# A change to a kernel

A Trainium2 kernel in Tile. Each change is traced through the code before it is run; then its result is given, and at the end why.

## The reference

~~~python
import math
import jax, jax.numpy as jnp
from jax import lax
import numpy as np
D_MODEL = 1024
BATCH = 1
SEQ = 1024
DEPTH = 2
GRID_W = 64
NUM_MIXERS = 2
HEAD_DIM = 64
MIX_WIDTH = D_MODEL
A_HEADS = MIX_WIDTH // HEAD_DIM
A_WIN_ROWS = 8
A_WIN_COLS = 16
B_Q_HEADS = MIX_WIDTH // HEAD_DIM
B_KV_HEADS = 4
B_QBLK = 128
ROPE_THETA = 10000.0
ROPE_SECTION = HEAD_DIM // 2
PLE_DIM = 256
NORM_EPS = 1e-6
kernel_name = "hybrid_natten_gqa_axial_rope_encoder"
def rms_norm(x, g):
    xf = x.astype(jnp.float32)
    y = xf * lax.rsqrt(jnp.mean(xf * xf, axis=-1, keepdims=True) + NORM_EPS)
    return (y * g.astype(jnp.float32)).astype(x.dtype)
def _na_indices(rows):
    win_r = min(A_WIN_ROWS, rows)
    win_c = A_WIN_COLS
    r = np.arange(rows)
    c = np.arange(GRID_W)
    rs = np.clip(r - win_r // 2, 0, rows - win_r)
    cs = np.clip(c - win_c // 2, 0, GRID_W - win_c)
    key_r = rs[:, None] + np.arange(win_r)[None, :]
    key_c = cs[:, None] + np.arange(win_c)[None, :]
    idx = key_r[:, None, :, None] * GRID_W + key_c[None, :, None, :]
    idx = idx.reshape(rows, GRID_W, win_r * win_c).astype(np.int32)
    dr = (key_r - r[:, None] + (A_WIN_ROWS - 1)).astype(np.int32)
    dc = (key_c - c[:, None] + (A_WIN_COLS - 1)).astype(np.int32)
    return idx, dr, dc
def mixer_a(h, w_in, rpb, w_out):
    b, s, _ = h.shape
    rows = s // GRID_W
    idx_np, dr, dc = _na_indices(rows)
    nk = idx_np.shape[-1]
    proj = h @ w_in
    q, k, v, gate = jnp.split(proj, 4, axis=-1)
    to_heads = lambda t: t.reshape(b, s, A_HEADS, HEAD_DIM).transpose(0, 2, 1, 3)
    q, k, v = to_heads(q), to_heads(k), to_heads(v)
    bias = rpb[:, dr[:, None, :, None], dc[None, :, None, :]]
    bias = bias.reshape(A_HEADS, rows, GRID_W, nk).transpose(1, 0, 2, 3)
    q_blk = q.reshape(b, A_HEADS, rows, GRID_W, HEAD_DIM).transpose(2, 0, 1, 3, 4)
    idx = jnp.asarray(idx_np)
    scale = 1.0 / math.sqrt(HEAD_DIM)
    def row_block(args):
        qb, ib, bb = args
        flat = ib.reshape(-1)
        kg = jnp.take(k, flat, axis=2).reshape(b, A_HEADS, GRID_W, nk, HEAD_DIM)
        vg = jnp.take(v, flat, axis=2).reshape(b, A_HEADS, GRID_W, nk, HEAD_DIM)
        sc = jnp.einsum('bhqd,bhqnd->bhqn', qb, kg).astype(jnp.float32) * scale
        sc = sc + bb.astype(jnp.float32)[None]
        pr = jax.nn.softmax(sc, axis=-1).astype(vg.dtype)
        return jnp.einsum('bhqn,bhqnd->bhqd', pr, vg)
    o = lax.map(row_block, (q_blk, idx, bias))
    o = o.transpose(1, 0, 3, 2, 4).reshape(b, s, MIX_WIDTH)
    return (o * jax.nn.silu(gate)) @ w_out
def _axial_rope(seq):
    t = jnp.arange(seq)
    row = (t // GRID_W).astype(jnp.float32)
    col = (t % GRID_W).astype(jnp.float32)
    n_freq = ROPE_SECTION // 2
    inv = jnp.power(ROPE_THETA, -jnp.arange(n_freq, dtype=jnp.float32) * 2.0 / ROPE_SECTION)
    ang_r = row[:, None] * inv[None, :]
    ang_c = col[:, None] * inv[None, :]
    return jnp.cos(ang_r), jnp.sin(ang_r), jnp.cos(ang_c), jnp.sin(ang_c)
def _rotate(x, cos, sin):
    x1, x2 = jnp.split(x, 2, axis=-1)
    return jnp.concatenate([x1 * cos - x2 * sin, x2 * cos + x1 * sin], axis=-1)
def _apply_axial_rope(x, tabs):
    cos_r, sin_r, cos_c, sin_c = tabs
    xf = x.astype(jnp.float32)
    xr = _rotate(xf[..., :ROPE_SECTION], cos_r, sin_r)
    xc = _rotate(xf[..., ROPE_SECTION:], cos_c, sin_c)
    return jnp.concatenate([xr, xc], axis=-1).astype(x.dtype)
def mixer_b(h, w_in, q_norm_g, k_norm_g, w_out):
    b, s, _ = h.shape
    group = B_Q_HEADS // B_KV_HEADS
    kv_w = B_KV_HEADS * HEAD_DIM
    proj = h @ w_in
    q, k, v, gate = jnp.split(proj, [MIX_WIDTH, MIX_WIDTH + kv_w, MIX_WIDTH + 2 * kv_w], axis=-1)
    q = rms_norm(q.reshape(b, s, B_Q_HEADS, HEAD_DIM), q_norm_g).transpose(0, 2, 1, 3)
    k = rms_norm(k.reshape(b, s, B_KV_HEADS, HEAD_DIM), k_norm_g).transpose(0, 2, 1, 3)
    v = v.reshape(b, s, B_KV_HEADS, HEAD_DIM).transpose(0, 2, 1, 3)
    tabs = _axial_rope(s)
    q = _apply_axial_rope(q, tabs)
    k = _apply_axial_rope(k, tabs)
    nb = s // B_QBLK
    q_blk = q.reshape(b, B_KV_HEADS, group, nb, B_QBLK, HEAD_DIM).transpose(3, 0, 1, 2, 4, 5)
    scale = 1.0 / math.sqrt(HEAD_DIM)
    def q_block(qb):
        sc = jnp.einsum('bkgqd,bksd->bkgqs', qb, k).astype(jnp.float32) * scale
        pr = jax.nn.softmax(sc, axis=-1).astype(v.dtype)
        return jnp.einsum('bkgqs,bksd->bkgqd', pr, v)
    o = lax.map(q_block, q_blk)
    o = o.transpose(1, 0, 4, 2, 3, 5).reshape(b, s, MIX_WIDTH)
    return (o * jax.nn.silu(gate)) @ w_out
def setup_inputs(seed: int = 0) -> dict:
    key = jax.random.key(seed)
    ks = jax.random.split(key, 16)
    n_a = (DEPTH + NUM_MIXERS - 1) // NUM_MIXERS
    n_b = DEPTH // NUM_MIXERS
    kv_w = B_KV_HEADS * HEAD_DIM
    b_in_w = 2 * MIX_WIDTH + 2 * kv_w
    nrm = lambda k, shape, fan: jax.random.normal(k, shape, jnp.float32) * (fan ** -0.5)
    gain = lambda k, shape: 1.0 + 0.05 * jax.random.normal(k, shape, jnp.float32)
    return {
        "x": jax.random.normal(ks[0], (BATCH, SEQ, D_MODEL), jnp.float32),
        "p": jax.random.normal(ks[1], (DEPTH, BATCH, SEQ, PLE_DIM), jnp.float32),
        "norm_g": gain(ks[2], (DEPTH, D_MODEL)),
        "a_w_in": nrm(ks[3], (n_a, D_MODEL, 4 * MIX_WIDTH), D_MODEL),
        "a_rpb": 0.1 * jax.random.normal(ks[4], (n_a, A_HEADS, 2 * A_WIN_ROWS - 1, 2 * A_WIN_COLS - 1), jnp.float32),
        "a_w_out": nrm(ks[5], (n_a, MIX_WIDTH, D_MODEL), MIX_WIDTH),
        "b_w_in": nrm(ks[6], (n_b, D_MODEL, b_in_w), D_MODEL),
        "b_q_norm": gain(ks[7], (n_b, HEAD_DIM)),
        "b_k_norm": gain(ks[8], (n_b, HEAD_DIM)),
        "b_w_out": nrm(ks[9], (n_b, MIX_WIDTH, D_MODEL), MIX_WIDTH),
        "ple_norm_g": gain(ks[10], (DEPTH, D_MODEL)),
        "ple_w_gate": nrm(ks[11], (DEPTH, D_MODEL, D_MODEL), D_MODEL),
        "ple_w_proj": nrm(ks[12], (DEPTH, PLE_DIM, D_MODEL), PLE_DIM),
        "final_norm_g": gain(ks[13], (D_MODEL,)),
    }
def reference(x, p, norm_g, a_w_in, a_rpb, a_w_out, b_w_in, b_q_norm, b_k_norm,
              b_w_out, ple_norm_g, ple_w_gate, ple_w_proj, final_norm_g):
    for i in range(DEPTH):
        h = rms_norm(x, norm_g[i])
        j = i // NUM_MIXERS
        if i % NUM_MIXERS == 0:
            y = mixer_a(h, a_w_in[j], a_rpb[j], a_w_out[j])
        else:
            y = mixer_b(h, b_w_in[j], b_q_norm[j], b_k_norm[j], b_w_out[j])
        x = x + y
        g = jax.nn.sigmoid(rms_norm(x, ple_norm_g[i]) @ ple_w_gate[i])
        x = x + g * (p[i] @ ple_w_proj[i])
    return rms_norm(x, final_norm_g)
_drawn_inputs = setup_inputs
def setup_inputs(seed=0):
    import zlib
    import numpy as np
    out = dict(_drawn_inputs(seed))
    spreads = {}
    factors = {'norm_g': 7.064, 'a_rpb': 8.0, 'b_q_norm': 8.0, 'b_k_norm': 8.0, 'ple_norm_g': 122.44}
    for name, (base, spread) in spreads.items():
        noise = np.random.default_rng([zlib.crc32(name.encode()), seed]).standard_normal(out[name].shape)
        drawn = base * np.exp(spread * noise) if base else spread * noise
        out[name] = __import__('jax').numpy.asarray(drawn.astype(out[name].dtype))
    for name, factor in factors.items():
        out[name] = (out[name] * factor).astype(out[name].dtype)
    return out
~~~

## The kernel

This version passes the check below. Parts that the changes do not touch are left out, as marked.

~~~python
import math
from contextlib import ExitStack
import numpy as np
import concourse.bass as bass
import concourse.tile as tile
from concourse import mybir
from concourse._compat import with_exitstack
from concourse.masks import make_identity
F32 = mybir.dt.float32
F32R = mybir.dt.float32r
BF16 = mybir.dt.bfloat16
I32 = mybir.dt.int32
AF = mybir.ActivationFunctionType
ALU = mybir.AluOpType
AX = mybir.AxisListType
PSUM = bass.MemoryType.PSUM
DRAM = bass.MemoryType.DRAM
NT = 8
KC = 8
D = 1024
HD = 64
NH = 16
EPS = 1e-6
BIG = 1e30
POOL1 = 4
POOL2 = 4
# ... lines 27 to 32 stand in the diff
        names += [("av", q, u) for u in range(2)]
    names += [("aqk", h) for h in range(16)]
    names += [("ag", p) for p in range(8)]
    for g in range(4):
        names += [("bq", g, u) for u in range(2)]
    for i in range(2):
        names += [("bkv", i, u) for u in range(2)]
    names += [("bg", p) for p in range(8)]
    for l in range(2):
        for hf in range(2):
# ... lines 43 to 52 left out
def lay_out(inp):
    g = {k: np.asarray(v) for k, v in inp.items()}
    W = np.empty((len(UNIT), 128, 1024), np.float32)
    def put(keys, cols, per):
        blk = cols.reshape(cols.shape[0] // 128, 128, -1).transpose(1, 0, 2)
        for u, key in enumerate(keys):
            W[UNIT[key]] = blk[:, u * per:(u + 1) * per].reshape(128, -1)
# ... lines 60 to 66 left out
    bq, bk, bv, bg = bw[:, :1024], bw[:, 1024:1280], bw[:, 1280:1536], bw[:, 1536:]
# ... lines 68 to 77 left out
        for hf in range(2):
# ... lines 79 to 90 left out
    rs = np.clip(r - 4, 0, 8)
# ... lines 92 to 112 left out
def trunk(ctx, tc, x, wts, rpb, gains, hgains, mask, rope, out):
# ... lines 114 to 116 left out
    wp1 = ctx.enter_context(tc.tile_pool(name="wp1", bufs=POOL1))
# ... lines 118 to 129 left out
    class Weights:
        def __init__(self):
            self.q = []
            self.staged = 0
            self.split = 0
            self.st = {}
            self.live = {0: 0, 1: 0, 2: 0, 3: 0}
            self.cap = {0: 99, 1: POOL1, 2: 0, 3: 0}
            self.alloc = {1: lambda: [wp1.tile([128, 1024], F32R, name=f"w{c}1") for c in "hl"]}
            self.clock = 0
            self.tiles = {}
            self.hold = None
            self.free_ht = False
            self.age = 3
            self.lag = 3
            self.last = -9
# ... lines 146 to 160 left out
        def pump(self, force=False):
            self.clock += 1
            self.stage(force)
            if self.split >= self.staged:
                return
            key, pid = self.q[self.split]
            if self.live[pid] >= self.cap[pid] or not (force or self.clock - self.st[key][1] >= self.age):
                return
            s, _ = self.st.pop(key)
            if key[0] == "y":
                t = key[2]
                s = s[:, :896].rearrange("p (k c) -> p k c", c=128)
                act.activation(HTh[:, t, 0:7], s, AF.Copy)
                dve.tensor_tensor(HTl[:, t, 0:7], s, HTh[:, t, 0:7], ALU.subtract)
                self.tiles[key] = (None, None, 0)
            else:
                hi, lo = self.alloc[pid]()
                act.activation(hi, s, AF.Copy)
                pool.tensor_tensor(lo, s, hi, ALU.subtract)
                self.tiles[key] = (hi, lo, pid)
                self.live[pid] += 1
            self.split += 1
            self.last = self.clock
# ... lines 184 to 193 left out
    WQ = Weights()
    WQ.hold = ("bg", 0)
    q = WQ.q
    q += [(("av", 0, 0), 1), (("av", 0, 1), 1), (("aqk", 0), 1)]
    for h in range(16):
        if h % 2 == 0:
            q.append((("ag", h // 2), 1))
        if h < 15:
            q.append((("aqk", h + 1), 1))
# ... lines 203 to 214 left out
    q += [(("bkv", 0, 0), 1), (("bkv", 0, 1), 1), (("bq", 0, 0), 1), (("bq", 0, 1), 1), (("bg", 0), 1)]
    for gi in range(4):
        if gi > 0:
            q.append((("bg", 2 * gi), 1))
        if gi == 1:
            q += [(("bkv", 1, u), 1) for u in range(2)]
        if gi < 3:
# ... lines 222 to 249 stand in the diff
        spent = done = 0.0
# ... lines 251 to 257 stand in the diff
                d = dense.pop(0)
                d[0]()
                spent += d[1]
                if d[2]:
# ... lines 262 to 268 stand in the diff
        st = {}
        items = []
        for k0, k1 in chunks(KC, kstep):
            def f(k0=k0, k1=k1):
                if k0 == 0:
                    st["ps"] = alloc()
                wh, wl = WQ.get(key)
                rh = HTh[:, 4 * hf:4 * hf + 4]
                rl = HTl[:, 4 * hf:4 * hf + 4]
                for k in range(k0, k1):
                    c = slice(k * 128, (k + 1) * 128)
                    split3(st["ps"], wh[:, c], wl[:, c], rh[:, :, k, :], rl[:, :, k, :], k == 0, k == KC - 1)
                if k1 == KC:
                    if release:
                        WQ.done(*release)
                    evac(st["ps"])
            items.append((f, 650.0 * (k1 - k0), k1 == KC))
        return items
    def proj_N(keys, t, ncol, alloc, evac, release=(), kstep=4):
        st = {}
        items = []
        per = 1024 // ncol
        nk = per * len(keys)
        for k0, k1 in chunks(nk, kstep):
            def f(k0=k0, k1=k1):
                if k0 == 0:
                    st["ps"] = alloc()
                for k in range(k0, k1):
                    wh, wl = WQ.get(keys[k // per])
                    c = slice((k % per) * ncol, (k % per + 1) * ncol)
                    split3(st["ps"], HTh[:, t, k, :], HTl[:, t, k, :], wh[:, c], wl[:, c], k == 0, k == nk - 1)
                if k1 == nk:
                    if release:
                        WQ.done(*release)
                    evac(st["ps"])
            items.append((f, 3 * (ncol / 2.4 + 3) * (k1 - k0), k1 == nk))
        return items
# ... lines 306 to 311 left out
    def norms(sb, stat, n, xns, xts, gt, eng):
        wk = sb.tile([128, 8], F32, name="wkn", bufs=2)
        dve.tensor_scalar(stat[:, 2:2 + n], stat[:, 0:n], 1.0 / D, EPS, op0=ALU.mult, op1=ALU.add)
        rsqrt(stat[:, 4:4 + n], stat[:, 2:2 + n], wk)
        for i in range(n):
            r = stat[:, 4 + i:5 + i]
            if eng[i]:
                dve.scalar_tensor_tensor(xns[i], xts[i], r, gt, op0=ALU.mult, op1=ALU.mult)
            else:
                act.activation(xns[i], xts[i], AF.Copy, scale=r)
                pool.tensor_tensor(xns[i], xns[i], gt, ALU.mult)
    def to_ht(pt, t, xn, cs=(0, 1)):
        for c in cs:
# ... lines 325 to 327 left out
            act.activation(HTh[:, t, 4 * c:4 * c + 4], ps, AF.Copy)
            dve.tensor_tensor(HTl[:, t, 4 * c:4 * c + 4], ps, HTh[:, t, 4 * c:4 * c + 4], ALU.subtract)
    def head_end(sb, h, hf, rs, Ops, ylive, layer, gg):
        pair = h // 2
        b = (h % 2) * 64
        if h % 2 == 0:
            Y = sb.tile([128, 512], F32, name="Y", bufs=2)
            rb = sb.tile([128, 512], F32, name="rb", bufs=2)
            ylive[pair, hf] = (Y, rb)
        Y, rb = ylive[pair, hf]
        rinv = sb.tile([128, 4], F32, name="rinv", bufs=2)
        dve.reciprocal(rinv, rs)
# ... lines 340 to 348 stand in the diff
        del ylive[pair, hf]
        def fin_last():
            dve.tensor_tensor(Y, Y, G, ALU.mult)
            dve.tensor_tensor(Y, Y, rb, ALU.mult)
            y3 = Y.rearrange("p (t c) -> p t c", t=4)
            ts = slice(4 * hf, 4 * hf + 4)
            act.activation(HTh[:, ts, 7, :], y3, AF.Copy)
            dve.tensor_tensor(HTl[:, ts, 7, :], y3, HTh[:, ts, 7, :], ALU.subtract)
        def fin():
            pool.tensor_tensor(Y, Y, G, ALU.mult)
            pool.tensor_tensor(Y, Y, rb, ALU.mult)
            sync.dma_start(yD[layer][4 * hf:4 * hf + 4, :, pair, :].rearrange("t p c -> p t c"),
                           Y.rearrange("p (t c) -> p t c", t=4))
        return fin_last if pair == 7 else fin
    def gate_items(key, pair, hf, alloc, sb, gg):
        def evac(ps):
            th = sb.tile([128, 512], F32, name="th", bufs=2)
# ... lines 366 to 374 stand in the diff
        for hf in range(2):
            for t in range(NT):
                def f(hf=hf, t=t):
                    ps = alloc()
                    wh, wl = WQ.get(("pp", l, hf))
                    for u in range(2):
                        ph, pl = WQ.get(("pt", l, u))
                        c = slice(u * 512, (u + 1) * 512)
                        s = slice(t * 128, (t + 1) * 128)
                        split3(ps, ph[:, s], pl[:, s], wh[:, c], wl[:, c], u == 0, u == 1)
                    o = sb.tile([128, 512], F32, name="th", bufs=2)
                    act.activation(o, ps, AF.Copy)
                    act.dma_start(ppD[l][t, :, hf * 512:(hf + 1) * 512], o)
                    if t == NT - 1:
                        WQ.done(("pp", l, hf))
                        if hf == 1:
# ... lines 391 to 411 stand in the diff
            one = es.enter_context(tc.tile_pool(name="aone", bufs=1))
            pd = es.enter_context(tc.tile_pool(name="apd", bufs=2, space=PSUM))
            psS = es.enter_context(tc.tile_pool(name="aps", bufs=2, space=PSUM))
            psT = es.enter_context(tc.tile_pool(name="apt", bufs=2, space=PSUM))
            psO = es.enter_context(tc.tile_pool(name="apo", bufs=2, space=PSUM))
            V = one.tile([128, NT, 4, 128], F32R, name="V")
            PTh = one.tile([128, NT * 3, 128], F32R, name="PTh")
            PTl = one.tile([128, NT * 3, 128], F32R, name="PTl")
            MK = one.tile([128, 5, 128], F32, name="MK")
            def dalloc():
# ... lines 422 to 424 left out
            gg, ylive = {}, {}
            QS, KA, KB, TB, RS, SP, OP = {}, {}, {}, {}, {}, {}, {}
            later = Later()
            def v_items(qd, t):
                keys = [("av", qd, 0), ("av", qd, 1)]
                def evac(ps):
                    v = ps.rearrange("p (h d) -> p h d", h=4)
                    act.activation(V[:, t, :, 0:64], v, AF.Copy)
                    dve.tensor_tensor(V[:, t, :, 64:128], v, V[:, t, :, 0:64], ALU.subtract)
                return [d[0] for d in proj_N(keys, t, 256, valloc, evac, release=keys if t == NT - 1 else ())]
            def qk_evac(h, hf):
                def evac(ps):
# ... lines 437 to 441 left out
                    lo, hi = slice(0, 64), slice(64, 128)
# ... lines 443 to 465 left out
            def f_S(h, j):
                k0, k1 = near(j)
                n = (k1 - k0 + 1) * 128
                ps = psS.tile([128, 512], F32, name="s")
                qt = QS[h][:, j * 128:(j + 1) * 128]
                ks = slice(k0 * 128, (k1 + 1) * 128)
                mm(ps[:, :n], qt, KA[h][:, ks], True, False)
                mm(ps[:, :n], qt, KB[h][:, ks], False, True)
                if j == 0:
                    RS[h] = sb.tile([128, 8], F32, name="rs", bufs=3)
                    tb = TB[h][:, 2:5:2]
                elif j == NT - 1:
                    tb = TB[h][:, 0:3:2]
                else:
                    tb = TB[h][:, 1:4]
                sp = sb.tile([128, 384], F32, name="sp", bufs=3)
                mn = sb.tile([128, 1], F32, name="mn", bufs=3)
                dve.tensor_tensor_reduce(out=sp[:, :n].rearrange("p (k c) -> p k c", c=128),
                                         in0=ps[:, :n].rearrange("p (k c) -> p k c", c=128), in1=tb,
                                         scale=1.0, scalar=1e38, op0=ALU.add, op1=ALU.min, accum_out=mn)
                SP[h, j] = (sp, mn)
            def f_E(h, j):
                k0, k1 = near(j)
                n = (k1 - k0 + 1) * 128
                sp, mn = SP[h, j]
                act.activation(sp[:, :n], sp[:, :n], AF.Exp, bias=mn, scale=-1.0, accum_out=RS[h][:, j:j + 1])
# ... lines 492 to 523 left out
            with ExitStack() as e2:
                ini = e2.enter_context(tc.tile_pool(name="ini", bufs=1))
                X, ss, wk = {}, {}, {}
# ... lines 527 to 530 left out
                wk = ini.tile([128, 24], F32, name="wki")
                def load(t):
                    X[t] = ini.tile([128, D], F32, name="X", bufs=7)
# ... lines 534 to 539 left out
                def scale(t):
# ... lines 541 to 566 left out
                vs = [v_items(0, t) for t in range(NT)]
# ... lines 568 to 593 left out
            sb = es.enter_context(tc.tile_pool(name="asb", bufs=2))
            WQ.alloc[3] = lambda: [qkp.tile([128, 1024], F32R, name=n) for n in ("KA", "KB")]
# ... lines 596 to 601 left out
            steps = [(h, j) for h in range(NH) for j in range(NT)]
# ... lines 603 to 607 left out
            for h in range(NH):
                att = []
                for j in range(NT):
                    n = h * NT + j
                    def head(h=h, j=j):
                        later.tick()
                        if j == 1 and h + 1 < NH:
                            table(h + 1)
                    att.append((head, CA[0]))
                    att.append((lambda h=h, j=j: f_T(h, j), CA[1]))
                    if n + 1 < len(steps):
                        att.append((lambda n=n: f_E(*steps[n + 1]), CA[2]))
                    if n + 2 < len(steps):
                        att.append((lambda n=n: f_S(*steps[n + 2]), CA[3]))
                    if n >= 2:
                        att += av_and_v(*steps[n - 2])
                    if h == 14 and j == 7:
                        att.append((open3, 0.0))
                if h == NH - 1:
                    att += [(lambda: f_AV(NH - 1, NT - 2), CA[4]), (lambda: f_AV(NH - 1, NT - 1), CA[4])]
                dense = []
                if h < NH - 1:
                    dense += qk_items(h + 1)
                p = h // 2
                if h < 14:
                    dense += gate_items("ag", p, h % 2, dalloc, sb, gg)
                elif h == 14:
                    dense += gate_items("ag", 7, 0, dalloc, sb, gg) + gate_items("ag", 7, 1, dalloc, sb, gg)
                else:
# ... lines 637 to 647 stand in the diff
            sb = es.enter_context(tc.tile_pool(name="bsb", bufs=2))
            pd = es.enter_context(tc.tile_pool(name="bpd", bufs=1, space=PSUM))
            psS = es.enter_context(tc.tile_pool(name="bps", bufs=2, space=PSUM))
            psT = es.enter_context(tc.tile_pool(name="bpt", bufs=2, space=PSUM))
            psO = es.enter_context(tc.tile_pool(name="bpo", bufs=1, space=PSUM))
            PTh = one.tile([128, NT, 256], F32R, name="PTh")
            PTl = one.tile([128, NT, 256], F32R, name="PTl")
            def dalloc():
                return pd.tile([128, 512], F32, name="d")
            gg, ylive = {}, {}
            KA, KB, V, QT, QST, P, RS, OP = {}, {}, {}, {}, {}, {}, {}, {}
            later = Later()
            pro = [False, 0]
            def qalloc():
                pro[1] += 1
                if pro[0] and pro[1] % 2:
                    return psO.tile([128, 512], F32, name="o")[:, :256]
# ... lines 665 to 694 stand in the diff
                eng.tensor_tensor(r3, r3, rs[:, :, None].to_broadcast([128, nh, 64]), ALU.mult)
            def q_items(g, eng):
                keys = [("bq", g, 0), ("bq", g, 1)]
                items = []
                st = {}
                for t in range(NT):
# ... lines 701 to 717 stand in the diff
                for t in range(4):
# ... lines 719 to 731 stand in the diff
                st = {}
                for t in range(NT):
                    def evac(ps, t=t):
                        if t == 0:
                            st["raw"] = qtp.tile([128, NT, 128], F32, name="qt")
                            for j in range(2):
# ... lines 738 to 761 stand in the diff
            def q_stack(pair, hf):
                g = pair // 2
                ps = psT.tile([128, 4, 128], F32, name="t")
                c = slice((pair % 2) * 128, (pair % 2) * 128 + 128)
                for t in range(4):
                    pe.transpose(ps[:, t], QT[g, hf][:, t, c], ident)
                raw = sb.tile([128, 512], F32, name="th")
                act.activation(raw, ps.rearrange("p t c -> p (t c)"), AF.Copy)
                for j in range(2):
# ... lines 771 to 777 stand in the diff
            WQ.alloc[3] = lambda: [kp.tile([128, 1024], F32R, name=n) for n in ("KA", "KB")]
            steps = [(2 * p + j, hf, t) for p in range(8) for hf in range(2) for j in range(2) for t in range(4)]
            def f_S(h, hf, t):
                g = h // 4
                ps = psS.tile([128, 1024], F32, name="s")
                qt = QST[h, hf][:, t * 128:(t + 1) * 128]
                for kk, kt in enumerate((KA[g], KB[g])):
                    for c in range(2):
                        mm(ps[:, c * 512:(c + 1) * 512], qt, kt[:, c * 512:(c + 1) * 512], kk == 0, kk == 1)
                if t == 0:
                    RS[h, hf] = sb.tile([128, 4], F32, name="rs", bufs=3)
                mn = sb.tile([128, 1], F32, name="mn", bufs=3)
                dve.tensor_reduce(mn, ps, axis=AX.X, op=ALU.min)
                P[h, hf, t] = (ps, mn)
            def f_E(h, hf, t):
                ps, mn = P[h, hf, t]
                p = sb.tile([128, 1024], F32, name="P")
                act.activation(p, ps, AF.Exp, bias=mn, scale=-1.0, accum_out=RS[h, hf][:, t:t + 1])
                P[h, hf, t] = p
            def f_T(h, hf, t):
                p = P.pop((h, hf, t))
                c = slice((t % 2) * 128, (t % 2) * 128 + 128)
                for b in range(2):
# ... lines 801 to 805 left out
                    act.activation(PTh[:, ks, c], ps, AF.Copy)
                    dve.tensor_tensor(PTl[:, ks, c], ps, PTh[:, ks, c], ALU.subtract)
            def f_AV(h, hf, t):
# ... lines 809 to 812 left out
                    v = V[h // 4][:, k]
                    mm(o, v, PTh[:, k], t == 1 and k == 0, False)
                    mm(o, v, PTl[:, k], False, t == 3 and k == NT - 1)
                if t == 3:
                    fin = head_end(sb, h, hf, RS[h, hf], OP.pop((h, hf)), ylive, 1, gg)
                    if fin:
                        later.add(3, fin)
# ... lines 820 to 838 stand in the diff
                for n in range(32 * g, 32 * g + 32):
                    h, hf, t = steps[n]
                    att.append((later.tick, CB[0]))
                    if n >= 2 and n % 2 == 0:
                        att.append((lambda n=n: f_AV(*steps[n - 1]), CB[1]))
                    att.append((lambda n=n: f_T(*steps[n]), CB[2]))
                    if n + 1 < len(steps):
                        att.append((lambda n=n: f_E(*steps[n + 1]), CB[3]))
                    if n + 2 < len(steps):
                        att.append((lambda n=n: f_S(*steps[n + 2]), CB[4]))
                    if h % 2 == 1 and t == 0 and n + 4 < len(steps):
                        hn, fn, _ = steps[n + 4]
                        att.append((lambda hn=hn, fn=fn: q_stack(hn // 2, fn), 0.0))
                    if n == 116:
                        att.append((free_ht, 0.0))
                if g == 3:
                    att.append((lambda: f_AV(*steps[-1]), CB[1]))
                def gates(p):
                    return [i for hf in range(2) for i in gate_items("bg", p, hf, dalloc, sb, gg)]
# ... lines 858 to 873 stand in the diff
        with ExitStack() as es:
            one = es.enter_context(tc.tile_pool(name="done", bufs=1))
            sb = es.enter_context(tc.tile_pool(name="dsb", bufs=2))
            ps_d = es.enter_context(tc.tile_pool(name="dps", bufs=4, space=PSUM))
            ps_t = es.enter_context(tc.tile_pool(name="dpt", bufs=4, space=PSUM))
            wp2 = es.enter_context(tc.tile_pool(name=f"wp2{l}", bufs=POOL2))
            X = [one.tile([128, D], F32, name=f"X{t}") for t in range(NT)]
            WQ.alloc[2] = lambda: [wp2.tile([128, 1024], F32R, name=f"w{c}2") for c in "hl"]
            WQ.cap[2] = POOL2
            for t in range(NT):
                WQ.get(("y", l, t))
            for u in range(4):
                WQ.get(("out", l, 0, u))
            xs = x if l == 0 else xD
            for t in range(NT):
                sync.dma_start(X[t], xs[t])
# ... lines 890 to 892 left out
            def alloc():
                return ps_d.tile([128, 512], F32, name="d")
# ... lines 895 to 903 left out
            for kind in ("out", "ple"):
                for hf in range(2):
                    cs = slice(hf * 512, (hf + 1) * 512)
                    keys = [(kind, l, hf, u) for u in range(4)]
                    parts = []
                    for t in range(NT):
                        def evac(ps, t=t):
# ... lines 911 to 914 left out
                            th = sb.tile([128, 512], F32, name="th")
# ... lines 916 to 918 left out
                        parts.append([d[0] for d in proj_N(keys, t, 512, alloc, evac, kstep=4,
                                                           release=keys if t == NT - 1 else ())])
# ... lines 921 to 944 left out
                            stat = sb.tile([128, 8], F32, name="ss", bufs=3)
# ... lines 946 to 987 left out
def kernel(**inputs):
# ... lines 989 to 992 left out
    aps = [nc.dram_tensor(f"in_{n}", arrays[n].shape, mybir.dt.from_np(arrays[n].dtype), kind="ExternalInput").ap()
           for n in NAMES]
    aps.append(nc.dram_tensor("out", (NT, 128, D), F32, kind="ExternalOutput").ap())
# ... lines 996 to 999 left out
~~~

## The check

Each version is built for the chip and then run in the instruction-level simulator with its race detector on. The run must end, and the outputs must be finite and agree with the reference within bounds. A version can fail by a data race, a semaphore race, a deadlock, NaN or inf, wrong values, a read of memory that it has not written, or a refusal by the build. The simulator fills memory that was never written with NaN and refuses most reads of bytes that still belong to an earlier tile. Tile gives a tile its slot at its first write; tiles of one tag take their slots in the order in which the code first writes them, while other ready work may be reordered; a deadlock over slots is found when the kernel is built.

## Change 1, to the kernel above

~~~diff
--- before.py
+++ after.py
@@ -27,6 +27,8 @@
 ROOM = 0.0
 CA = (1.0, 1.0, 1.0, 1.0, 1.0)
 CB = (1.0, 1.0, 1.0, 1.0, 1.0)
+GP = 1
+DG, DR, DQ, DM, DY, NP = 2, 2, 2, 1, 1, 4
 def weight_units():
     names = []
     for q in range(4):
@@ -222,28 +224,52 @@
             q += [(("bq", gi + 1, u), 1) for u in range(2)]
         q.append((("bg", 2 * gi + 1), 1))
     tail_units(1)
+    class Later:
+        def __init__(self):
+            self.l = []
+        def add(self, n, f):
+            self.l.append([n, f])
+        def tick(self):
+            for e in list(self.l):
+                e[0] -= 1
+                if e[0] <= 0:
+                    self.l.remove(e)
+                    e[1]()
+        def flush(self):
+            for e in self.l:
+                e[1]()
+            self.l = []
+    post = Later()
     def mm(ps, a, b, first, last):
         pe.matmul(ps, a, b, start=first, stop=last, skip_group_check=True)
     def split3(ps, ah, al, bh, bl, first, last):
         mm(ps, ah, bh, first, False)
         mm(ps, ah, bl, False, False)
         mm(ps, al, bh, False, last)
-    def rsqrt(dst, ms, wk):
+    def rsqrt_ops(dst, ms, wk):
         n = dst.shape[1]
         mi = ms.bitcast(I32)
         y, a, h = wk[:, 0:n], wk[:, n:2 * n], wk[:, 2 * n:3 * n]
         yi = y.bitcast(I32)
-        dve.tensor_scalar(yi, mi, 1, None, op0=ALU.logical_shift_right)
-        dve.tensor_scalar(yi, yi, -1, 0x5F3759DF, op0=ALU.mult, op1=ALU.add)
-        dve.tensor_scalar(h, ms, -0.5, None, op0=ALU.mult)
+        ops = [lambda: dve.tensor_scalar(yi, mi, 1, None, op0=ALU.logical_shift_right),
+               lambda: dve.tensor_scalar(yi, yi, -1, 0x5F3759DF, op0=ALU.mult, op1=ALU.add),
+               lambda: dve.tensor_scalar(h, ms, -0.5, None, op0=ALU.mult)]
         for i in range(3):
-            dve.tensor_tensor(a, y, y, ALU.mult)
-            dve.tensor_tensor(a, a, h, ALU.mult)
-            dve.scalar_tensor_tensor(dst if i == 2 else y, a, 1.5, y, op0=ALU.add, op1=ALU.mult)
+            to = dst if i == 2 else y
+            ops += [lambda: dve.tensor_tensor(a, y, y, ALU.mult),
+                    lambda: dve.tensor_tensor(a, a, h, ALU.mult),
+                    lambda to=to: dve.scalar_tensor_tensor(to, a, 1.5, y, op0=ALU.add, op1=ALU.mult)]
+        return ops
+    def rsqrt(dst, ms, wk):
+        for f in rsqrt_ops(dst, ms, wk):
+            f()
+    def pulse():
+        WQ.pump()
+        post.tick()
     def mix(att, dense, lead=0, room=0.0):
         for f, _, _ in dense[:lead]:
             f()
-            WQ.pump()
+            pulse()
         dense = list(dense[lead:])
         total = sum(d[1] for d in dense)
         span = sum(c for _, c in att)
@@ -251,7 +277,7 @@
         since = 1e9
         for f, c in att:
             f()
-            WQ.pump()
+            pulse()
             done += c
             since += c
             while dense and since >= room and spent < total * done / span - 1e-6:
@@ -262,7 +288,7 @@
                     since = 0.0
         for d in dense:
             d[0]()
-            WQ.pump()
+            pulse()
     def chunks(n, size):
         return [(i, min(i + size, n)) for i in range(0, n, size)]
     def proj_T(key, hf, alloc, evac, release=(), kstep=2):
@@ -340,9 +366,9 @@
         rD = dram.tile([4, 128], F32, name="rD", bufs=4)
         sync.dma_start(rD.rearrange("j p -> p j"), rinv)
         sync.dma_start(rb[b:b + 64], bass.AP(tensor=rD.tensor, offset=rD.offset, ap=[[0, 64], [1, 512]]))
-        T = sb.tile([128, 512], F32, name="th", bufs=2)
-        act.activation(T[0:64], Ops[64:128], AF.Copy, scale=0.5)
-        dve.scalar_tensor_tensor(Y[b:b + 64], Ops[0:64], 0.5, T[0:64], op0=ALU.mult, op1=ALU.add)
+        yh = Y[b:b + 64]
+        act.activation(yh, Ops[64:128], AF.Copy, scale=0.5)
+        post.add(DY, lambda: dve.scalar_tensor_tensor(yh, Ops[0:64], 0.5, yh, op0=ALU.mult, op1=ALU.add))
         if h % 2 == 0:
             return None
         G = gg.pop((pair, hf))
@@ -366,9 +392,14 @@
             G = sb.tile([128, 512], F32, name="G", bufs=3)
             act.activation(G, ps, AF.Copy)
             act.activation(th, G, AF.Tanh, scale=0.5)
-            pool.tensor_tensor(th, th, G, ALU.mult)
-            pool.tensor_tensor(G, th, G, ALU.add)
             gg[pair, hf] = G
+            def fold():
+                if GP:
+                    pool.tensor_tensor(th, th, G, ALU.mult)
+                    pool.tensor_tensor(G, th, G, ALU.add)
+                else:
+                    dve.scalar_tensor_tensor(G, th, 1.0, G, op0=ALU.add, op1=ALU.mult)
+            post.add(0 if GP else DG, fold)
         return proj_T((key, pair), hf, alloc, evac, release=[(key, pair)] if hf else ())
     def pp_items(l, alloc, sb):
         items = []
@@ -391,21 +422,6 @@
                             WQ.done(("pt", l, 0), ("pt", l, 1))
                 items.append((f, 1300.0, True))
         return items
-    class Later:
-        def __init__(self):
-            self.l = []
-        def add(self, n, f):
-            self.l.append([n, f])
-        def tick(self):
-            for e in list(self.l):
-                e[0] -= 1
-                if e[0] <= 0:
-                    self.l.remove(e)
-                    e[1]()
-        def flush(self):
-            for e in self.l:
-                e[1]()
-            self.l = []
     def mixer_a():
         with ExitStack() as es:
             qkp = es.enter_context(tc.tile_pool(name="qkp", bufs=2))
@@ -637,11 +653,12 @@
                     WQ.free_ht = True
                     dense += pp_items(0, dalloc, sb)
                 mix(att, dense, 4 if h == 0 else 0)
+            post.flush()
             later.flush()
             WQ.cap[3] = 0
     def mixer_b(pend):
         with ExitStack() as es:
-            qtp = es.enter_context(tc.tile_pool(name="qtp", bufs=4))
+            qtp = es.enter_context(tc.tile_pool(name="qtp", bufs=3))
             vp = es.enter_context(tc.tile_pool(name="vp", bufs=3))
             kp = es.enter_context(tc.tile_pool(name="kp", bufs=3))
             one = es.enter_context(tc.tile_pool(name="bone", bufs=1))
@@ -665,30 +682,39 @@
                 return pd.tile([128, 512], F32, name="d")[:, :256]
             def rope_in(dst, raw, tab, eng):
                 nh = raw.shape[1] // 64
-                t1 = sb.tile([128, 256], F32, name="t1", bufs=1)[:, :nh * 64]
                 t2 = sb.tile([128, 256], F32, name="t2", bufs=1)[:, :nh * 64]
                 def v(a):
                     return a.rearrange("p (h g s f) -> p h g s f", h=nh, g=2, s=2)
                 def tb(i, s):
                     w = tab[:, i].rearrange("p (g s f) -> p g s f", g=2, s=2)[:, None, :, s]
                     return w.to_broadcast([128, nh, 2, 16])
-                eng.tensor_tensor(t1.rearrange("p (h d) -> p h d", h=nh), raw.rearrange("p (h d) -> p h d", h=nh),
-                                  tab[:, 0][:, None].to_broadcast([128, nh, 64]), ALU.mult)
                 for s in range(2):
                     eng.tensor_tensor(v(t2)[:, :, :, s], v(raw)[:, :, :, 1 - s], tb(1, s), ALU.mult)
-                eng.tensor_tensor(dst, t1, t2, ALU.add)
+                eng.tensor_tensor(dst.rearrange("p (h d) -> p h d", h=nh), raw.rearrange("p (h d) -> p h d", h=nh),
+                                  tab[:, 0][:, None].to_broadcast([128, nh, 64]), ALU.mult)
+                eng.tensor_tensor(dst, dst, t2, ALU.add)
             def load_tab(kind, t):
-                tab = sb.tile([128, 2, 64], F32, name="tab", bufs=1)
+                tab = sb.tile([128, 2, 64], F32, name="tab", bufs=2)
                 sync.dma_start(tab, ropeD[kind, t])
                 return tab
             def sumsq(ps, nh, ss):
-                t1 = sb.tile([128, 256], F32, name="t2", bufs=1)[:, :nh * 64]
+                t1 = sb.tile([128, 256], F32, name="t1", bufs=1)[:, :nh * 64]
                 act.activation(t1, ps, AF.Square)
-                dve.reduce_sum(ss, t1.rearrange("p (h d) -> p h d", h=nh), axis=AX.X)
-            def finish_norm(raw, ss, n, eng):
-                wk = sb.tile([128, 48], F32, name="wk", bufs=1)
-                dve.tensor_scalar(ss, ss, 1.0 / HD, EPS, op0=ALU.mult, op1=ALU.add)
-                rsqrt(ss, ss, wk)
+                return lambda: dve.reduce_sum(ss, t1.rearrange("p (h d) -> p h d", h=nh), axis=AX.X)
+            def normed(t):
+                return range(t - 3, t + 1) if t % 4 == 3 else ()
+            def finish_norm(ss, tiles, eng):
+                wk = sb.tile([128, 96], F32, name="wk", bufs=1)
+                ops = [lambda: dve.tensor_scalar(ss, ss, 1.0 / HD, EPS, op0=ALU.mult, op1=ALU.add)]
+                ops += rsqrt_ops(ss, ss, wk)
+                per = -(-len(ops) // (2 if pro[0] else NP))
+                at = DR
+                for i in range(0, len(ops), per):
+                    post.add(at, lambda i=i: [f() for f in ops[i:i + per]])
+                    at += 1
+                for raw, rs in tiles:
+                    post.add(at, lambda raw=raw, rs=rs: scale_tile(raw, rs, eng))
+                    at += 0 if pro[0] else 1
             def scale_tile(raw, rs, eng):
                 nh = rs.shape[1]
                 r3 = raw.rearrange("p (h d) -> p h d", h=nh)
@@ -701,17 +727,24 @@
                     def evac(ps, t=t):
                         if t % 4 == 0:
                             QT[g, t // 4] = qtp.tile([128, 4, 256], F32, name="qt")
-                            st["ss"] = sb.tile([128, 16], F32, name="ss")
-                        tab = load_tab(0, t)
+                        if t == 0:
+                            st["ss"] = sb.tile([128, 32], F32, name="ss")
+                        tab = st.pop("tab")
                         raw = QT[g, t // 4][:, t % 4]
                         act.activation(raw, ps, AF.Copy)
-                        sumsq(raw, 4, st["ss"][:, 4 * (t % 4):4 * (t % 4) + 4])
-                        rope_in(raw, raw, tab, eng)
-                        if t % 4 == 3:
-                            finish_norm(None, st["ss"], 16, eng)
-                            for i in range(4):
-                                scale_tile(QT[g, t // 4][:, i], st["ss"][:, 4 * i:4 * i + 4], eng)
-                    items += proj_N(keys, t, 256, qalloc, evac, release=keys if t == NT - 1 else ())
+                        red = sumsq(raw, 4, st["ss"][:, 4 * t:4 * t + 4])
+                        def rot():
+                            red()
+                            rope_in(raw, raw, tab, eng)
+                        post.add(DR, rot)
+                        us = normed(t)
+                        if us:
+                            finish_norm(st["ss"][:, 4 * us[0]:4 * t + 4],
+                                        [(QT[g, u // 4][:, u % 4], st["ss"][:, 4 * u:4 * u + 4]) for u in us], eng)
+                    def alloc(t=t):
+                        st["tab"] = load_tab(0, t)
+                        return qalloc()
+                    items += proj_N(keys, t, 256, alloc, evac, release=keys if t == NT - 1 else ())
                 return items
             def k_stack(i, raw, hf):
                 ps = psT.tile([128, 4, 128], F32, name="t")
@@ -719,13 +752,17 @@
                     pe.transpose(ps[:, t], raw[:, 4 * hf + t], ident)
                 s = slice(hf * 512, (hf + 1) * 512)
                 pf = ps.rearrange("p t c -> p (t c)")
+                kr = sb.tile([128, 512], F32, name="th")
+                act.activation(kr, pf, AF.Copy)
                 for j in range(2):
                     own, oth = slice(64 * j, 64 * j + 64), slice(64 - 64 * j, 128 - 64 * j)
                     ka, kb = KA[2 * i + j], KB[2 * i + j]
-                    act.activation(ka[own, s], pf[own], AF.Copy)
-                    act.activation(ka[oth, s], pf[own], AF.Copy)
-                    dve.tensor_tensor(kb[own, s], pf[own], ka[own, s], ALU.subtract)
-                    dve.tensor_copy(kb[oth, s], kb[own, s])
+                    act.activation(ka[own, s], kr[own], AF.Copy)
+                    act.activation(ka[oth, s], kr[own], AF.Copy)
+                    def lo(own=own, oth=oth, ka=ka, kb=kb):
+                        dve.tensor_tensor(kb[own, s], kr[own], ka[own, s], ALU.subtract)
+                        dve.tensor_tensor(kb[oth, s], kr[own], ka[own, s], ALU.subtract)
+                    post.add(DQ + j, lo)
             def kv_items(i, eng):
                 keys = [("bkv", i, 0), ("bkv", i, 1)]
                 items = []
@@ -738,24 +775,32 @@
                                 V[2 * i + j] = vp.tile([128, NT, 128], F32R, name="V")
                                 KA[2 * i + j] = kp.tile([128, 1024], F32R, name="KA")
                                 KB[2 * i + j] = kp.tile([128, 1024], F32R, name="KB")
-                        if t % 4 == 0:
-                            st["ss"] = sb.tile([128, 8], F32, name="ss")
-                        tab = load_tab(1, t)
+                            st["ss"] = sb.tile([128, 32], F32, name="ss")[:, :16]
+                        tab = st.pop("tab")
                         raw = st["raw"]
                         kv = sb.tile([128, 512], F32, name="th")[:, :256]
                         act.activation(kv, ps, AF.Copy)
-                        sumsq(kv[:, :128], 2, st["ss"][:, 2 * (t % 4):2 * (t % 4) + 2])
+                        red = sumsq(kv[:, :128], 2, st["ss"][:, 2 * t:2 * t + 2])
+                        vs = []
                         for j in range(2):
                             v = V[2 * i + j][:, t]
                             c = kv[:, 128 + 64 * j:192 + 64 * j]
                             act.activation(v[:, :64], c, AF.Copy)
-                            eng.tensor_tensor(v[:, 64:], c, v[:, :64], ALU.subtract)
-                        rope_in(raw[:, t], kv[:, :128], tab, eng)
-                        if t % 4 == 3:
-                            finish_norm(None, st["ss"], 8, eng)
-                            for u in range(4):
-                                scale_tile(raw[:, t - 3 + u], st["ss"][:, 2 * u:2 * u + 2], eng)
-                    items += proj_N(keys, t, 256, qalloc, evac, release=keys if t == NT - 1 else ())
+                            vs.append((v, c))
+                        def rot():
+                            red()
+                            rope_in(raw[:, t], kv[:, :128], tab, eng)
+                            for v, c in vs:
+                                eng.tensor_tensor(v[:, 64:], c, v[:, :64], ALU.subtract)
+                        post.add(DR, rot)
+                        us = normed(t)
+                        if us:
+                            finish_norm(st["ss"][:, 2 * us[0]:2 * t + 2],
+                                        [(raw[:, u], st["ss"][:, 2 * u:2 * u + 2]) for u in us], eng)
+                    def alloc(t=t):
+                        st["tab"] = load_tab(1, t)
+                        return qalloc()
+                    items += proj_N(keys, t, 256, alloc, evac, release=keys if t == NT - 1 else ())
                 for hf in range(2):
                     items.append((lambda hf=hf: k_stack(i, st["raw"], hf), 450.0, False))
                 return items
@@ -771,7 +816,7 @@
                     own, oth = slice(64 * j, 64 * j + 64), slice(64 - 64 * j, 128 - 64 * j)
                     qs = sb.tile([128, 512], F32R, name="QS", bufs=3)
                     act.activation(qs[own], raw[own], AF.Copy)
-                    dve.tensor_tensor(qs[oth], raw[own], qs[own], ALU.subtract)
+                    post.add(DQ, lambda qs=qs, own=own, oth=oth: dve.tensor_tensor(qs[oth], raw[own], qs[own], ALU.subtract))
                     QST[2 * pair + j, hf] = qs
             def free_ht():
                 WQ.free_ht = True
@@ -820,19 +865,18 @@
             pro[0] = True
             kv, qi = kv_items(0, dve), q_items(0, dve)
             glue = lambda f: (f, 0.0, False)
-            pre = kv[:-2] + qi[:6] + kv[-2:-1] + qi[6:10] + kv[-1:] + qi[10:12]
-            pre += [glue(lambda: q_stack(0, 0)), glue(lambda: f_S(*steps[0])), glue(lambda: f_E(*steps[0])),
-                    glue(lambda: f_S(*steps[1]))]
-            pre += qi[12:]
-            for hf in range(2):
-                pre += gate_items("bg", 0, hf, dalloc, sb, gg)
+            pre = kv[:-2] + qi[:6] + kv[-2:-1] + qi[6:10] + kv[-1:] + qi[10:14]
+            fill = qi[14:] + [d for hf in range(2) for d in gate_items("bg", 0, hf, dalloc, sb, gg)]
+            pre += [glue(lambda: q_stack(0, 0))] + fill[:3]
+            pre += [glue(lambda: f_S(*steps[0]))] + fill[3:4] + [glue(lambda: f_E(*steps[0]))] + fill[4:5]
+            pre += [glue(lambda: f_S(*steps[1]))] + fill[5:]
             for i, d in enumerate(pre):
                 if i >= 2 and i % 2 == 0 and pend:
                     to_ht(psT, *pend.pop(0))
                 if not pend:
                     WQ.hold = None
                 d[0]()
-                WQ.pump()
+                pulse()
             pro[0] = False
             for g in range(4):
                 att = []
@@ -858,16 +902,16 @@
                 dense = []
                 if g > 0:
                     dense += gates(2 * g)
-                if g == 1:
-                    dense += kv_items(1, pool)
                 if g < 3:
                     qi = q_items(g + 1, pool)
-                    dense += qi[:len(qi) // 2] + gates(2 * g + 1) + qi[len(qi) // 2:]
+                    kv = kv_items(1, pool) if g == 1 else [None, None]
+                    dense += kv[:-2] + qi[:8] + [k for k in kv[-2:] if k] + gates(2 * g + 1) + qi[8:]
                 else:
                     WQ.free_ht = False
                     WQ.cap[3] = 2
                     dense += gates(2 * g + 1) + pp_items(1, dalloc, sb)
                 mix(att, dense, room=ROOM)
+            post.flush()
             later.flush()
             WQ.cap[3] = 0
     def dense_phase(l):
~~~

### Trace

1. Diff order.
 - Constants `GP, DG, DR, DQ, DM, DY, NP = 1, 2, 2, 2, 1, 1, 4`.
 - `Later` moves up and gains the instance `post`. `rsqrt` becomes a list of closures. `pulse()` is `WQ.pump()` plus `post.tick()`.
 - `mix` pulses after lead items, after each att item, and after leftover dense items.
 - `head_end` drops T (tag "th") and stages in `Y[b:b+64]`, with the DVE half delayed by 1.
 - The gate `fold` is delayed. `post.flush()` precedes both `later.flush()` calls.
 - qtp goes from 4 slots to 3. `rope_in` loses t1, "tab" gets 2 slots, and `sumsq` uses "t1" and returns its reduce.
 - `finish_norm` is spread over pulses; "ss" becomes [128,32] and "wk" [128,96].
 - `k_stack` goes through kr ("th"). `q_stack` delays its low half.
 - The prologue is reordered, and at g==1 the two k_stacks move behind `qi[:8]`.

2. Closures. `to=to` and `i=i` are bound early. `y, a, h, ops, per` belong to one call. In the evacs, `raw`, `tab`, `red` and `vs` are locals of one evac call. `tick` iterates a copy in insertion order, so `rot` of t=3 (delay 2) fires before the first norm ops, also delay 2. The op list is 1+3+9=13 long, as in the old sequence. wk needs 3*16=48 columns and has 96.

3. `head_end`. Could the next use of Ops be traced before the delayed read? f_AV is an att item, and `f()` is followed at once by `pulse()`, so delay 1 fires there, before the next f_AV. `fin` waits three `later.tick` calls in mixer_b and four in mixer_a, so it follows. The last f_AV has its own pulse too. Arithmetic: Y = 0.5*hi, then 0.5*Ops[0:64] + Y, as before.

4. Operand legality of that instruction at b=64: in0 is PSUM from partition 0, in1 is SBUF from partition 64, output is SBUF 64. The Trainium skill's page on VectorE perf modes limits start partitions for pairs of SBUF inputs; here only one input is in SBUF, and only one is in PSUM. `kr[own]` with `ka[own,s]` is a pair of SBUF inputs starting at one partition, so the quadrant hang does not arise.

5. Gate fold. Could `fin` read G before fold? At least one pulse lies between them, and `fin` is later still. In mixer_b the tight case is g=1, gates(3), hf 0. Total is 10400+21056+10528+900+10400+10528 = 63812, and span is 144. Its fourth item starts once spent is 42884+3900=46784, a fraction of 0.733, after att 106. head_end of pair 3 hf 0 is called at relative n=24, when 109 att units are done. So `gg.pop` finds G, fold has fired at the pulse after att 107, and `fin` comes three ticks later. The total is unchanged by the reorder, apart from where the 900 of k_stack sits.

6. rope and norm delays in the prologue. An evac falls on every second item. `rot` has delay 2: one pulse after its own item, the second after the next, so it fires before the next evac rewrites "t1". `load_tab` of t+1 is traced before rot t, using the second "tab" slot; t+2 comes after rot t. `per` = ceil(13/2)=7 gives ops at 2 and 3 and all scales at 4. For kv t=7 the scales fire after `qi[2]`; `k_stack` 0 stands after `qi[:6]`. For q t=3 (`qi[7]`) the scales fire after `qi[8]`, the k_stack glue between included, or `qi[10]` at the latest; q_stack(0,0) stands after `qi[13]`. KB's lows (2 and 3 pulses) fire inside `qi[10:14]`. The qs low fires after `fill[0]`; f_S(steps[0]) comes after three fill items. All producers precede their reads.

7. In `mix`, dense items have no pulse of their own inside the while. Could two evacs fall between pulses? Per att unit the budget is 31456/144=218 at g=0 and about 443 at g=1, against items of 1316, so there are about three pulses per item. NP=4 gives ops at 2..5 and scales at 6..9. At g=1 the k_stacks are eight items (about 24 pulses) behind kv t=7. QT[g+1,1] is finished late, with `qi[15]`, but is first read by q_stack at relative n=4, about 20 pulses on. QT[g+1,0] is read at relative n=28, long after `qi[7]`. q_stack at n feeds f_S traced at n+2, more than DQ=2 pulses later.

8. qtp with 3 slots. Prologue: raw0, QT00, QT01. At g=0, QT10 takes raw0's slot. QT11 is written by the evac of t=4, whose item starts at (20928+1316)/31456=0.707, near n=22; QT00's last reader, q_stack(1,0), is at n=12. At g=1, QT10 and QT11 are live and raw1 takes the third. QT20 is first written near fraction 0.51, relative n=16, while raw1 still waits for its k_stacks; QT10's last reader is q_stack(3,0) at n=12, so a slot is free. QT21 follows the k_stacks. At g=2, QT30 takes the free slot, and QT31 (0.78, n=25) comes after q_stack(5,0) at n=12. At most three are live.

9. "th" at g=1. k_stack 0 falls after att 95, q_stack(3,1) is called next, then k_stack 1 after att 96. kr of k_stack 1 is the third "th", and its first write is traced before k_stack 0's j=1 low (delay 3), which reads the first. Is that a cycle? The low reads only kr 0 and ka, both written by ScalarE instructions traced earlier, and the low's output KB[3] needs KB[0], whose reads ended with g=0. The new kr need not wait for it: the second "th", the raw of q_stack(3,1), has its last reads (delay 2) traced at the pulse after att 96, before k_stack 1, so its slot can serve the new kr. This corrects any reading of the delays as always closing before the next "th".

10. K order: k_stacks stand at 41984/63812=0.658; the first f_S with KA[2] is traced at relative n=30. V and KA need three slots each, as before. Weight order bkv, bq, bg is unchanged, as k_stack fetches no weight.

11. `rope_in` in place: t2 takes both swapped products from raw before dst overwrites it, then dst gets cos*raw, then + t2. Correct for dst equal to raw. The st["ss"] slices 4t and 2t are disjoint, and each group is fully reduced before its norm. The kv slice reaches column 16 of 32.

12. Space: qtp frees 4 KiB and "tab" adds 512 bytes, while ss and wk grow by a few hundred bytes. No PSUM tag is added: 1+4+2+1=8 banks stay.

13. Weighing. No fault was followed to its end. The riskiest access is the deferred `scalar_tensor_tensor` with PSUM at partition 0 and SBUF at 64, closed by only one SBUF input being present; next is the "th" turnover of step 9, closed by the reads of q_stack(3,1)'s raw being traced before k_stack 1. Small residual doubt goes to a slot cycle in the build and to unseen lines. The forecast is a pass.

Verdict before the run: it passes the check (chance of passing: 82 in 100).

### Result

The version passed the check.

## Why change 1 passed

A near version gave wrong values:

~~~text
output 0 (1, 1024, 1024): relative error 4.462e-01 (under 2e-2 is asked for); farthest at (0, 137, 618): 0.787514865398407 for -2.2932076454162598
~~~

From that version to this one:

~~~diff
--- before.py
+++ after.py
@@ -703,6 +703,5 @@
                 return lambda: dve.reduce_sum(ss, t1.rearrange("p (h d) -> p h d", h=nh), axis=AX.X)
             def normed(t):
-                n = 4 if pro[0] else 8
-                return range(t + 1 - n, t + 1) if (t + 1) % n == 0 else ()
+                return range(t - 3, t + 1) if t % 4 == 3 else ()
             def finish_norm(ss, tiles, eng):
                 wk = sb.tile([128, 96], F32, name="wk", bufs=1)
@@ -904,9 +903,8 @@
                 if g > 0:
                     dense += gates(2 * g)
-                if g == 1:
-                    dense += kv_items(1, pool)
                 if g < 3:
                     qi = q_items(g + 1, pool)
-                    dense += qi[:len(qi) // 2] + gates(2 * g + 1) + qi[len(qi) // 2:]
+                    kv = kv_items(1, pool) if g == 1 else [None, None]
+                    dense += kv[:-2] + qi[:8] + [k for k in kv[-2:] if k] + gates(2 * g + 1) + qi[8:]
                 else:
                     WQ.free_ht = False
~~~

The risk is that deferred norm work is traced after its reader. The tile framework orders accesses as the code issues them, so a late `scale_tile` becomes a legal write after the read, and no race is reported. Outside the prologue `finish_norm` posts its ops at 2 to 5 pulses and its scales from 6.

Here `return range(t - 3, t + 1) if t % 4 == 3 else ()` finishes each half of Q on its own. `dense += kv[:-2] + qi[:8] + [k for k in kv[-2:] if k] + ...` puts eight items, about 24 pulses, between the last kv evac and `k_stack`. QT[g+1,0] is scaled soon after `qi[7]`, well before its `q_stack` at relative n=28.

The near version, outside the prologue, normed all eight tiles at t=7, with scales at 6 to 13 pulses. At g=1 its two `k_stack` items stood directly behind that evac, two and four att steps later, so they transposed unscaled K. At g=0 the last Q item starts at 30140/31456 of the span, after att 138 and past n=28, so `q_stack` took unscaled QT[1,0]; g=1 and g=2 do the same to QT[2,0] and QT[3,0]. Both fit finite values with relative error 4.462e-01. The message does not name the tensor; by the printed code both faults occur, and neither was run alone.

On a chip. No chip run of this version is shown, and a pass in the simulator leaves that open.

The trace in hindsight. Step 7 decided it: it counted the pulses from each norm to `k_stack` and `q_stack`, the distances that the near version breaks.

False details:
- Step 6, "fire after `qi[8]`": the Q scales have delay 4 from `qi[7]`, so they fire at the pulse of the second `k_stack`, behind `qi[9]`.
- Step 6, "KB's lows (2 and 3 pulses) fire inside `qi[10:14]`": true of the second `k_stack` only; the first one's fire after `qi[6]` and `qi[7]`.
- Step 7, "31456/144=218": at g=0 the first AV is skipped by `n >= 2`, so the span is 143 and the budget 220, about six pulses per item there.

None of these changes an order that matters. The pass settles the step 9 doubt about a "th" slot cycle in the build.

To carry over. When normalisation is moved into delayed callbacks, count the ticks from the posting to the first reader in every loop pass, since a reader issued before the callback gets unscaled data without any race report.
